# A change to a kernel

A Trainium2 kernel in raw Bass. Each change is traced through the code before it is run; then its result is given, and at the end why.

## The inputs

From the reference program:

~~~python
D_MODEL = 1024
BATCH = 1
SEQ = 512
DEPTH = 2
MIX_WIDTH = 2 * D_MODEL
HEAD_DIM = 64
BLOCK = 128
SWA_HEADS = (MIX_WIDTH // 4) // HEAD_DIM
SWA_KV_HEADS = SWA_HEADS // 4
SWA_WINDOW = 128
FOX_HEADS = (MIX_WIDTH // 4) // HEAD_DIM
SSM_HEAD_DIM = 64
SSM_HEADS = (MIX_WIDTH // 2) // SSM_HEAD_DIM
SSM_GROUPS = 2
SSM_STATE = 128
SSM_CONV = 4
SSM_CHUNK = 128
MEM_TOKENS = 256
MEM_HEADS = 4
MEM_HEAD_DIM = D_MODEL // MEM_HEADS
ROPE_THETA = 10000.0
EPS = 1e-6
NEG_INF = -1e30
SWA_W = SWA_HEADS * HEAD_DIM
SWA_KV_W = SWA_KV_HEADS * HEAD_DIM
FOX_W = FOX_HEADS * HEAD_DIM
SSM_W = SSM_HEADS * SSM_HEAD_DIM
SSM_BC_W = SSM_GROUPS * SSM_STATE
SSM_CONV_W = SSM_W + 2 * SSM_BC_W
IN_SPLITS = (SWA_W, SWA_KV_W, SWA_KV_W, SWA_W,
             FOX_W, FOX_W, FOX_W, FOX_HEADS, FOX_W,
             SSM_W, SSM_CONV_W, SSM_HEADS)
IN_W = SWA_W + 2 * SWA_KV_W + SWA_W + 4 * FOX_W + FOX_HEADS + SSM_W + SSM_CONV_W + SSM_HEADS
GRID_W = 64
CTX_LEN = 256
NA_HEADS = 6
def setup_inputs(seed=0):
    out = dict(first_inputs(seed))
    for name, value in second_inputs(seed + 1).items():
        if name != "x":
            out[name + "_2"] = value
    return out
def setup_inputs(seed=0):
    import zlib
    import numpy as np
    out = dict(_drawn_inputs(seed))
    spreads = {}
    factors = {'swa_sinks': 8.0,
     'ssm_norm_w': 2.934,
     'norm_xq_w': 8.0,
     'norm_mem_w': 8.0,
     'ctx_2': 2.879,
     'na_q_norm_2': 8.0,
     'na_k_norm_2': 8.0,
     'na_rpb_2': 6.704,
     'hg_norm_2': 2.961}
    for name, (base, spread) in spreads.items():
        noise = np.random.default_rng([zlib.crc32(name.encode()), seed]).standard_normal(out[name].shape)
        drawn = base * np.exp(spread * noise) if base else spread * noise
        out[name] = jnp.asarray(drawn.astype(out[name].dtype))
    for name, factor in factors.items():
        out[name] = (out[name] * factor).astype(out[name].dtype)
    return out
~~~

## The kernel

This version passes the check below. Parts that the changes do not touch are left out, as marked.

~~~python
import concourse.bass as bass
from concourse import mybir
from contextlib import ExitStack
import numpy as np
P = 128
D_MODEL, SEQ, DEPTH, MEM, CTX = 1024, 512, 2, 256, 256
KT = D_MODEL // P
ALL = SEQ + CTX
HD = 64
EPS = 1e-6
NEG = -1e30
GRID, NA_COLS, RPB_ROWS = 64, 16, 15
# ... lines 13 to 35 left out
def build(nc, names, out):
# ... lines 37 to 40 left out
    with ctx:
# ... lines 42 to 60 left out
        acc_o = sb("acc_o", ALL)
# ... lines 62 to 66 left out
        banks = [ctx.enter_context(nc.psum_tensor(f"bank{i}", [P, 512], f32)) for i in range(8)]
# ... lines 68 to 74 left out
        def sem(name):
            return ctx.enter_context(nc.semaphore(name))
        w_loaded = [sem(f"w_loaded{i}") for i in range(RING + 12)]
        tokens_turned = sem("tokens_turned")
        tokens_stored = sem("tokens_stored")
        slots_ready = sem("slots_ready")
        rows_in = [sem(f"rows_in{n}") for n in range(3)]
        w_turn = sem("w_turn")
        x_in = [sem(f"x_in{i}") for i in range(4)]
        first_consts_in = sem("first_consts_in")
        params_in = sem("params_in")
        rest_in = sem("rest_in")
        out_done = sem("out_done")
        ctx_in = sem("ctx_in")
        table_in = sem("table_in")
        table_room = sem("table_room")
        cond_ready = sem("cond_ready")
        mod_rows_ready = sem("mod_rows_ready")
        one_hot_ready = sem("one_hot_ready")
        gather_read = sem("gather_read")
        zeros_made = sem("zeros_made")
        zeros_stored = sem("zeros_stored")
        rows_scaled = sem("rows_scaled")
        rows_added = sem("rows_added")
        sums_in = sem("sums_in")
        quarters_ready = sem("quarters_ready")
        one_hot_read = sem("one_hot_read")
        scaled_ready = sem("scaled_ready")
        gates_ready = sem("gates_ready")
        inputs_read = sem("inputs_read")
# ... lines 105 to 110 stand in the diff
        product_done = sem("product_done")
        result_ready = sem("result_ready")
        full_for_act, full_for_dve = sem("full_for_act"), sem("full_for_dve")
        freed_by_act, freed_by_dve = sem("freed_by_act"), sem("freed_by_dve")
        act_step, dve_step = sem("act_step"), sem("dve_step")
        squares_ready = sem("squares_ready")
        root_ready = sem("root_ready")
        head_ready = sem("head_ready")
        conv_full = sem("conv_full")
        conv_freed = sem("conv_freed")
        operand_ready = sem("operand_ready")
        max_ready = sem("max_ready")
        exp_ready = sem("exp_ready")
        prob_ready = sem("prob_ready")
        act_input = sem("act_input")
        act_output = sem("act_output")
        raw_ready = sem("raw_ready")
        head_done = sem("head_done")
        memory_read = sem("memory_read")
        UNITS = {"swa": 10, "fox": 17, "ssm": 20, "mod": 48, "out1": 16, "mem": 32,
                 "na": 15, "hgrn": 15, "out2": 8, "moe": 1 + N_EXPERTS * EXPERT_UNITS}
        PHASES = list(UNITS)
        ORDER = [(1, l, p) for l in range(DEPTH) for p in PHASES[:6]] + [(2, l, p) for l in range(DEPTH) for p in PHASES[6:]]
        OUT_ROOM, TOKEN_ROOM, INPUT_ROOM = range(RING, RING + 6), range(RING + 6, RING + 8), range(RING + 8, RING + 12)
        def room(slot):
            if slot < RING:
# ... lines 137 to 164 left out
        class Engine:
# ... lines 166 to 170 left out
            def notify(self, s):
                self.done[s.name] = self.done.get(s.name, 0) + 1
                self.eng.sem_inc(s, 1)
            def link(self, ins, s=None, wait=True):
                s = s or self.step
                self.done[s.name] = self.done.get(s.name, 0) + 1
                ins.then_inc(s, 1)
                if wait:
                    self.eng.wait_ge(s, self.done[s.name])
# ... lines 180 to 344 left out
        N_CH = ALL // P
        FLOW = ([4, 5, 0, 1, 2, 3], [5, 4, 3, 2, 1, 0])
        PASSES = [(p, d) for p in range(HG_PAIRS) for d in range(2)]
        def chunk_ends(p, d):
            return hg_a[d][:, p, :].rearrange("p (c n) -> p c n", c=N_CH)[:, :, P - 1 if d == 0 else 0]
# ... lines 350 to 352 left out
        def key_difference(eng, i):
            p, d = PASSES[i]
            by = lambda v: v.rearrange("p (c n) -> p c n", c=N_CH)
            ends = chunk_ends(p, d).rearrange("p (c n) -> p c n", n=1).to_broadcast([P, N_CH, P])
# ... lines 357 to 378 left out
        def wanted(l, chunk):
            return need_ctx(l) or chunk < T // P
# ... lines 381 to 432 left out
        hidden_t = [v.rearrange("p (k s) -> p k s", k=4) for v in (rstd[:, 0:512], flat(12032, 512), acc_o[:, 0:512])]
# ... lines 434 to 458 left out
        def pe_second(pe, me, claim, freed, all_read, mm, weights, project, project_tokens, quarter_squares, add_quarters, attention, unit):
            def project2(b, src, reader="act", fresh=False, parts=range(2)):
# ... lines 461 to 463 left out
                for s in parts:
# ... lines 465 to 470 left out
                    ins.then_inc(full_for_act if reader == "act" else full_for_dve, 1)
            def tokens2(b, src, grid=None):
# ... lines 473 to 475 left out
                for j in range(6):
# ... lines 477 to 482 left out
                    if j in (3, 5):
                        ins.then_inc(full_for_act, 1)
# ... lines 485 to 493 left out
            def hgrn(l):
                def head_sums(p):
                    pe.wait_ge(squares_ready, me.nth(squares_ready))
                    for s in parts_of(l):
                        claim(4 + s, "act")
                        mm(banks[4 + s][:, 0:(T, CTX)[s]], cst(C_HEADS), head_norm_at(l)[p][0][:, SPANS[s]], True,
                           True).then_inc(full_for_act, 1)
                for i, (p, d) in enumerate(PASSES):
                    scaled = level_sets(l)[i % 2]
                    pe.wait_ge(operand_ready, me.nth(operand_ready))
                    for s in range(2):
# ... lines 505 to 508 left out
                        ins.then_inc(full_for_act, 1)
# ... lines 510 to 512 left out
                    for ci in range(N_CH + 1):
                        if ci < N_CH:
                            c = FLOW[d][ci]
                            cs = slice(c * P, (c + 1) * P)
                            if wanted(l, c):
                                for n in range(8):
                                    for hh in range(2):
                                        r, b = slice(hh * 64, hh * 64 + 64), 2 * hh + n // 4
                                        if n % 4 == 0:
                                            claim(b, "product")
                                            made[c, hh, n // 4] = freed["product"]
                                        a, bb = ((scaled[n][r, cs], scaled[n][r, cs]) if n < 7 else
                                                 (hg_z[r, 3 * d + p, cs], hg_q[r, p, cs]))
                                        ins = mm(banks[b][:, n % 4 * P:(n % 4 + 1) * P], a, bb, True, True)
                                        if n % 4 == 3:
                                            ins.then_inc(full_for_dve, 1)
                                        if len(made) == 1:
                                            ins.then_inc(keys_read, 1)
                        if ci < N_CH - 1:
                            if ci == 0:
                                pe.wait_ge(freed_by_act, keys_by_token)
                            claim(6 + ci % 2, "state")
                            for hh in range(2):
                                of = slice(hh * HD, hh * HD + HD)
                                ins = mm(banks[6 + ci % 2][of, 0:HD], k_tok[:, c * P + hh * HD:c * P + hh * HD + HD],
                                         hg_v[:, c, p * P + hh * HD:p * P + hh * HD + HD], True, True)
                            ins.then_inc(full_for_dve, 1)
                        if ci == 0 and i in (2, 4):
                            head_sums(p - 1)
                        if ci >= 1:
                            c = FLOW[d][ci - 1]
                            cs = slice(c * P, (c + 1) * P)
                            b = 4 + (ci - 1) % 2
                            if not wanted(l, c):
# ... lines 547 to 553 stand in the diff
                            for n in range(4):
                                for hh in range(2):
                                    of = slice(hh * HD, hh * HD + HD)
                                    if n == 0:
                                        if ci >= 2:
                                            mm(banks[b][of, 0:P], states[(ci - 1) % 2][of, :], q_exp[of, cs], True, False)
                                        pe.wait_ge(product_done, made[c, hh, 1])
                                    ins = mm(banks[b][of, 0:P], hg_v[:, c, p * P + hh * 64:p * P + hh * 64 + 64],
# ... lines 562 to 568 stand in the diff
                w = weights()
                for s in range(1 + both):
                    claim(s, "act")
                    for k in range(KT):
                        tile_ready()
                        of = slice(32 * (k % 4), 32 * (k % 4) + 32)
                        ins = mm(banks[s][of, 0:(T, CTX)[s]], w[:, k, 0:32], h[:, k, SPANS[s]], k < 4, k >= 4)
                        if s == 0 and k == 0:
                            ins.then_inc(w_turn, 1)
                    ins.then_inc(full_for_act, 1)
                parts_read = freed["act"]
                def turn_tokens(groups):
                    for n in groups:
                        b, j, g = 4 + n % 4, n // 2, n % 2
                        claim(b, "act")
                        for k in range(4):
                            ins = nc.tensor.transpose(banks[b][:, k * P:(k + 1) * P], h[:, 4 * g + k, j * P:(j + 1) * P],
                                                      ident)
                        ins.then_inc(full_for_act, 1)
                turn_tokens(range(2))
                pe.wait_ge(freed_by_act, parts_read)
                claim(2, "dve")
                for j in range(n_tok):
                    ins = mm(banks[2][:, j * 16:j * 16 + 16], logit_parts[:, j * P:(j + 1) * P], cst(C_EXPERTS, 16), True, True)
                ins.then_inc(full_for_dve, 1)
                turn_tokens(range(2, 6))
                pe.wait_ge(operand_ready, me.nth(operand_ready))
                for s in range(1 + both):
# ... lines 597 to 601 left out
                    ins.then_inc(full_for_dve, 1)
# ... lines 603 to 609 left out
                ins.then_inc(full_for_dve, 1)
                all_read("act")
                def slot_tokens():
# ... lines 613 to 619 left out
                    ins.then_inc(full_for_dve, 1)
                def turn_rows():
                    at["rows"] = at.get("rows", 0) + 1
                    for n in range(2 * (2 + both)):
# ... lines 624 to 630 left out
                        ins.then_inc(full_for_act, 1)
                    return freed["act"]
                def transpose_one_hots(q):
                    for n in [*(n for n, _ in spread_of(both, q)), *[2] * both]:
# ... lines 635 to 638 left out
                        ins.then_inc(full_for_act, 1)
                def scatter(q, written):
                    for f in range(KT):
# ... lines 642 to 647 left out
                        ins.then_inc(full_for_dve, 1)
                        yield
                def expert_pass(what, operand, rounds, reader, between=None):
                    base = first_bank[what]
                    groups = slot_groups(both)
                    for r in range(rounds):
                        w = []
                        for g, (bank, wide, members) in enumerate(groups):
                            if r == 0:
                                claim(base + bank, None)
                            while len(w) <= members[-1]:
                                w.append(weights(2))
                            for kk in range(2):
                                for n, e in enumerate(members):
                                    k = 2 * r + kk
                                    ins = mm(banks[base + bank][wide * n:wide * n + wide, :], operand(e, k, wide),
                                             w[e][:, kk, :], k == 0, k == 2 * rounds - 1)
                                    if n == 0 and kk == 0 and (g == 0 or bank == 1):
                                        ins.then_inc(w_turn, 1 if g == 0 else 2)
                                    elif n == 0 and kk == 1 and bank == 1:
                                        ins.then_inc(w_turn, 1)
                            if r == rounds - 1:
                                ins.then_inc(full_for_act if reader == "act" else full_for_dve, 1)
                                claim(base + bank, reader)
# ... lines 672 to 683 left out
                def transpose_hidden():
                    for n, (m, _, _) in enumerate(slot_groups(both)):
# ... lines 686 to 690 left out
                        ins.then_inc(full_for_act, 1)
# ... lines 692 to 728 left out
                for f in range(KT):
# ... lines 730 to 736 left out
                    ins.then_inc(full_for_dve, 1)
                pe.wait_ge(sums_in, 16)
                for f in range(KT):
# ... lines 740 to 746 left out
                    ins.then_inc(full_for_dve, 1)
            def second_layer(l):
                norms()
                def head_sum(n):
                    pe.wait_ge(squares_ready, me.nth(squares_ready))
                    for s in head_parts(l, n):
                        claim(4 + s, "act")
                        mm(banks[4 + s][:, 0:(T, CTX)[s]], cst(C_HEADS), head_sq[n][:, SPANS[s]], True,
                           True).then_inc(full_for_act, 1)
                def rotation(n):
                    pe.wait_ge(head_ready, me.nth(head_ready))
                    for s in head_parts(l, n):
                        claim(6 + s, "dve")
                        mm(banks[6 + s][:, 0:(T, CTX)[s]], cst(C_ROT2), (na_q if n < 3 else na_k)[:, n % 3, SPANS[s]],
                           True, True).then_inc(full_for_dve, 1)
# ... lines 762 to 809 left out
        def act_second(act, me, A, bank_full, evacuate, squares, quarters, deviations, logs, attention):
            def await_input():
                act.wait_ge(act_input, me.nth(act_input))
            def norms(l, shift, both=True, fresh=True):
# ... lines 814 to 825 left out
                for s in range(1 + both):
                    for k in range(KT):
                        await_input()
                        o = h[:, k, SPANS[s]]
                        if s == both and k == KT - 1:
                            me.link(A(o, o, ACT.Identity, bias=modc(l, shift, k, s)))
                            me.notify(operand_ready)
                        else:
                            me.link(A(o, o, ACT.Identity, bias=modc(l, shift, k, s)), operand_ready, wait=False)
            def evacuate2(b, dst, func=ACT.Copy, parts=range(2), **kw):
                for s in parts:
                    evacuate(dst[:, SPANS[s]], banks[b + s][:, 0:(T, CTX)[s]], func, **kw)
            def evacuate_tokens(b, dst, n):
                for s in range(2):
                    m = (4, 2)[s]
                    evacuate(dst[:, 4 * s:4 * s + m, n * P:(n + 1) * P],
# ... lines 842 to 847 left out
                    me.link(A(lbv[:, 6:12], lbv[:, 6:12], ACT.Ln, bias=1.0))
                act.wait_ge(freed_by_act, me.done["freed_by_act"])
                e = hg_a[d][:, :, :]
                me.link(A(e, hg_z[:, 3 * d:3 * d + 3, :], ACT.Abs))
                me.link(A(e, e, ACT.Exp, scale=-1.0))
                me.link(A(e, e, ACT.Ln, bias=1.0), act_output, wait=False)
            def gate_keys(d):
                await_input()
                k = hg_z[:, 3 * d:3 * d + 3, :]
                me.link(A(k, k, ACT.Exp), act_output, wait=False)
                for n in range(3):
                    await_input()
                    e = hg_tmp[(3 * d + n) % 4]
                    me.link(A(e, e, ACT.Abs))
                    me.link(A(e, e, ACT.Exp, scale=-1.0))
                    me.link(A(e, e, ACT.Ln, bias=1.0), act_output, wait=False)
            def exponentials(l, i):
                w = slice(0, width(l))
                def difference():
                    if i == 0:
                        await_input()
                    else:
                        act.wait_ge(differences_ready, me.nth(differences_ready))
                difference()
                me.link(A(k_exp, k_exp, ACT.Exp), key_exp_ready if i else act_output, wait=False)
                for n in range(7):
# ... lines 874 to 879 stand in the diff
                    me.link(A(head_norm_at(l)[p][0][:, w], acc_o[:, w], ACT.Square), squares_ready, wait=False)
                def head_deviations(p):
                    o = head_norm_at(l)[p][1]
                    for s in parts_of(l):
                        bank_full()
                        me.link(A(o[:, SPANS[s]], banks[4 + s][:, 0:(T, CTX)[s]], ACT.Ln, scale=1.0 / HD, bias=EPS),
                                freed_by_act, wait=s == parts_of(l)[-1])
                    me.link(A(o[:, w], o[:, w], ACT.Exp, scale=-0.5), root_ready, wait=False)
                for i, (p, d) in enumerate(PASSES):
                    if i > 0:
                        await_input()
                    if i in (2, 4):
                        head_squares(p - 1)
                    me.link(A(q_exp[:, w], hg_a[d][:, p, w], ACT.Exp), wait=False)
                    me.link(A(last_dec, chunk_ends(p, d), ACT.Exp), act_output, wait=False)
                    for s in range(2):
                        m = (4, 2)[s]
                        evacuate(k_tok[:, 4 * s * P:(4 * s + m) * P], banks[4 + s][:, 0:m * P])
                    if i in (2, 4):
                        head_deviations(p - 1)
                    if i + 1 < len(PASSES):
                        exponentials(l, i + 1)
                await_input()
                head_squares(HG_PAIRS - 1)
                head_deviations(HG_PAIRS - 1)
            def experts(both):
                n_tok = 6 if both else 4
                for s in range(1 + both):
                    evacuate(logit_parts[:, SPANS[s]], banks[s][:, 0:(T, CTX)[s]])
                for n in range(2 * n_tok):
# ... lines 910 to 913 left out
                    evacuate(h_tok[:, j, g * 512:(g + 1) * 512], banks[4 + n % 4][:, :])
                    if g:
                        act.wait_ge(freed_by_act, me.done["freed_by_act"])
                        me.notify(tokens_turned)
                def gathered_out(q):
                    for n in range(6 if both else 4):
                        bank_full()
                        g = slice(4 * (n % 2), 4 * (n % 2) + 4)
                        bank = banks[6 + n % 2][:, :]
                        if n < 4:
                            me.link(A(gathered[q % 2][n // 2][:, :, g, 0:CAP].rearrange("p e k s -> p k e s"),
                                      bank.rearrange("p (k e s) -> p k e s", k=4, e=2), ACT.Copy), freed_by_act, wait=False)
                        else:
                            quad = bank.rearrange("p (k e s) -> p k e s", k=4, e=4)
# ... lines 928 to 931 left out
                    me.notify(gather_read)
                def gate_out(q):
                    for m, _, _ in slot_groups(both):
                        bank_full()
                        me.link(A(hidden[m], banks[first_bank["gate", q] + m][:, :], ACT.Silu), freed_by_act)
                        me.notify(act_output)
                def hidden_out():
                    for n, (m, _, _) in enumerate(slot_groups(both)):
                        evacuate(hidden_t[m], banks[6 + n % 2][:, :].rearrange("p (k s) -> p k s", k=4))
                def spread_out(q):
                    for n, o in spread_of(both, q):
                        evacuate(o, banks[6 + n][:, :])
                    if both:
                        evacuate(spread_c[q], banks[6][:, 0:CTX])
                    me.notify(one_hot_read)
                def down_out(q, half):
                    cols = slice(half * 512, half * 512 + 512)
                    for m, _, _ in slot_groups(both):
                        o = out_c[:, q, cols] if m == 2 else out_e[:, 2 * q + m, cols]
                        evacuate(o, banks[first_bank[f"down{half}", q] + m][:, :])
# ... lines 952 to 954 left out
                for q in range(N_QUADS):
# ... lines 956 to 963 left out
                    if both and q + 1 < N_QUADS:
                        act.wait_ge(freed_by_act, me.done["freed_by_act"])
                        me.notify(rows_scaled)
            def second_layer(l):
                logs()
                norms(l, 0, True, l == 0)
                def head_deviations(n):
                    w = slice(0, width(l) if n < 3 else ALL)
                    for s in head_parts(l, n):
                        bank_full()
# ... lines 974 to 1009 left out
                me.notify(inputs_read)
# ... lines 1011 to 1022 left out
        def dve_second(dve, me, V, bank_full, await_, norm, attention):
# ... lines 1024 to 1032 left out
            def add_gated(l, gate, order, both):
                for n in range(KT):
                    for s in range(1 + both):
                        bank_full()
                        o = x[:, n, SPANS[s]]
                        me.link(V.scalar_tensor_tensor(out=o, in0=banks[order(n) + s][:, 0:(T, CTX)[s]],
                                                       scalar=modc(l, gate, n, s), in1=o, op0=ALU.mult, op1=ALU.add),
                                freed_by_dve)
                    if n % 2:
                        me.notify(act_input)
            def conv(l):
                z, at = conv_in, (1, T + 3)
                me.link(V.memset(z, 0.0))
                for n in range(6):
                    for s in parts_of(l):
                        bank = banks[7][:, 0:(T, CTX)[s]]
                        zz = z[:, at[s]:at[s] + (T, CTX)[s]]
                        await_(conv_full)
                        if n % 3 == 0:
                            me.link(V.tensor_copy(zz, bank), conv_freed)
                        elif n % 3 == 1:
                            me.link(V.tensor_tensor(zz, zz, bank, ALU.mult), conv_freed)
                        else:
# ... lines 1056 to 1064 left out
                            me.link(V.tensor_tensor(o, o, bank, ALU.mult), conv_freed)
                        yield
            def head_norms(l):
# ... lines 1068 to 1075 left out
                for n in range(6):
                    for s in head_parts(l, n):
                        t = (na_q if n < 3 else na_k)[:, n % 3, SPANS[s]]
                        tmp, turned = acc_o[:, SPANS[s]], rstd[:, SPANS[s]]
                        bank_full()
                        bank = banks[6 + s][:, 0:(T, CTX)[s]]
                        if n < 3:
                            me.link(V.scalar_tensor_tensor(out=tmp, in0=bank, scalar=HD ** -0.5, in1=sin[:, SPANS[s]],
                                                           op0=ALU.mult, op1=ALU.mult), freed_by_dve)
                            me.link(V.scalar_tensor_tensor(out=turned, in0=t, scalar=HD ** -0.5, in1=cos[:, SPANS[s]],
                                                           op0=ALU.mult, op1=ALU.mult))
                        else:
                            me.link(V.tensor_tensor(tmp, bank, sin[:, SPANS[s]], ALU.mult), freed_by_dve)
# ... lines 1089 to 1094 left out
                me.notify(operand_ready)
            def gates(l):
# ... lines 1097 to 1100 left out
                me.notify(act_input)
# ... lines 1102 to 1110 left out
                for d in range(2):
# ... lines 1112 to 1123 left out
                    for n in range(3):
# ... lines 1125 to 1128 left out
                        for c in range(N_CH):
# ... lines 1130 to 1134 left out
                me.notify(gates_ready)
            def hgrn(l):
# ... lines 1137 to 1150 left out
                def normed(p):
                    await_(root_ready)
                    me.link(V.scalar_tensor_tensor(out=acc_o[:, w], in0=acc_o[:, w], scalar=par2(l, B_HGN),
                                                   in1=head_norm_at(l)[p][1][:, w], op0=ALU.mult, op1=ALU.mult))
                    me.link(V.tensor_tensor(mix[:, 3 + p, w], mix[:, 3 + p, w], acc_o[:, w], ALU.mult))
# ... lines 1156 to 1162 left out
                for i, (p, d) in enumerate(PASSES):
# ... lines 1164 to 1167 left out
                    for ci in range(N_CH + 1):
                        here = ci < N_CH and wanted(l, FLOW[d][ci])
                        def product(k):
                            hh, half = k % 2, k // 2
                            if half:
                                dve.wait_ge(product_done, me.done[product_done.name] - 1)
                            me.link(V.copy_predicated(level_sums[d][(ci + 1) % 2][:, hh * 512:(hh + 1) * 512],
                                                      masks[:, half * 512:(half + 1) * 512],
                                                      banks[2 * hh + half][:, :]), product_done, wait=False)
                        if here:
                            for k in range(3):
                                bank_full()
                                product(k)
                            fourth_full = me.nth(full_for_dve)
                        last_full, state_full = state_full, me.nth(full_for_dve) if ci < N_CH - 1 else None
                        if last_full:
                            c = FLOW[d][ci - 1]
                            dve.wait_ge(full_for_dve, last_full)
                            of_chunk = banks[6 + (ci - 1) % 2][:, 0:HD]
                            if ci == 1:
                                me.link(V.tensor_copy(states[1], of_chunk), state_ready)
                            else:
                                me.link(V.scalar_tensor_tensor(out=states[ci % 2], in0=states[(ci - 1) % 2],
                                                               scalar=last_dec[:, c:c + 1], in1=of_chunk, op0=ALU.mult,
                                                               op1=ALU.add), state_ready)
                        if here and ci == 0:
                            dve.wait_ge(full_for_dve, fourth_full)
                            product(3)
                        if ci == 0:
                            await_(act_output)
# ... lines 1198 to 1210 stand in the diff
                            product(3)
                        if ci >= 1 and i + 1 < len(PASSES):
                            level(i + 1, ci - 1)
                            if ci == N_CH:
                                level(i + 1, ci)
                    me.notify(act_input)
                normed(HG_PAIRS - 1)
                me.notify(operand_ready)
            def choose(both):
                me.link(V.memset(left, -1.0))
                bank_full()
                n_tok = 6 if both else 4
                v3 = lambda v: v.rearrange("p (j e) -> p j e", j=6)[:, 0:n_tok, :]
                b3 = lambda v: v[:, 0:n_tok].rearrange("p (j e) -> p j e", e=1).to_broadcast([P, n_tok, 16])
                me.link(V.reduce_max(row_max[:, 0:n_tok], v3(banks[2][:, 0:96]), AX.X))
                me.link(V.tensor_tensor(v3(aff), v3(banks[2][:, 0:96]), b3(row_max), ALU.subtract), freed_by_dve)
                me.notify(act_input)
                await_(act_output)
                me.link(V.reduce_sum(row_sum[:, 0:n_tok], v3(aff), AX.X))
                me.link(V.reciprocal(row_sum[:, 0:n_tok], row_sum[:, 0:n_tok]))
                me.link(V.tensor_tensor(v3(aff), v3(aff), b3(row_sum), ALU.mult), operand_ready)
                for s in range(1 + both):
                    rows = CTX_ROWS if s else slice(0, 16)
                    bank_full()
                    me.link(V.tensor_copy(left[rows, 0:(T, CTX)[s]], banks[s][rows, 0:(T, CTX)[s]]), freed_by_dve)
                for n in range(CAP // 8):
# ... lines 1237 to 1243 left out
                bank_full()
                me.link(V.tensor_copy(rank_tok[:, 0:n_tok * 16], banks[2][:, 0:n_tok * 16]), freed_by_dve)
# ... lines 1246 to 1253 left out
            def chosen_tokens(q, both):
                n = 2 + both
                bank_full()
                found = banks[6][:, 0:5 * n].rearrange("p (n v) -> p n v", v=5)
                me.link(V.tensor_copy(slot_tok[:, 3 * q:3 * q + n].rearrange("p (n v) -> p n v", v=1), found[:, :, 0:1]))
                me.notify(slots_ready)
# ... lines 1260 to 1267 left out
                me.notify(freed_by_dve)
            def experts(l, both):
# ... lines 1270 to 1275 left out
                def scattered(q):
                    for f in range(KT):
                        bank_full()
                        o = x[:, f, 0:T]
                        me.link(V.scalar_tensor_tensor(out=o, in0=banks[2 + 3 * (f % 2)][:, :], scalar=modc(l, 5, f, 0),
                                                       in1=o, op0=ALU.mult, op1=ALU.add), freed_by_dve)
                        if q == N_QUADS - 1:
                            me.notify(result_ready)
                        yield
                earlier = iter(())
                for q in range(N_QUADS):
# ... lines 1287 to 1290 left out
                    for m, _, _ in slot_groups(both):
                        await_(act_output)
                        bank_full()
                        me.link(V.scalar_tensor_tensor(out=hidden[m], in0=hidden[m], scalar=slot_val[:, 3 * q + m:3 * q + m + 1],
                                                       in1=banks[first_bank["up", q] + m][:, :], op0=ALU.mult, op1=ALU.mult),
                                freed_by_dve)
                        me.notify(operand_ready)
# ... lines 1298 to 1309 left out
                if both:
                    for s in (1, 0):
                        for n in range(KT):
                            bank_full()
                            o = x[:, n, SPANS[s]]
                            me.link(V.scalar_tensor_tensor(out=o, in0=banks[2 * (n % 2) + s][:, 0:(T, CTX)[s]],
                                                           scalar=modc(l, 5, n, s), in1=o, op0=ALU.mult, op1=ALU.add),
                                    freed_by_dve)
                            if s == 0 and n % 2:
                                me.notify(act_input)
            def second_layer(l):
                me.notify(table_room)
# ... lines 1322 to 1403 left out
        def _(pe):
# ... lines 1405 to 1407 left out
            free_sem = {"act": freed_by_act, "dve": freed_by_dve, "exp": exp_ready, "raw": raw_ready, "state": state_ready, "product": product_done, "conv": conv_freed}
            full_sem = {"act": full_for_act, "dve": full_for_dve}
            unit = [0]
            def claim(b, freer):
                if b in last_reader:
                    pe.wait_ge(*last_reader.pop(b))
                if freer is None:
                    return
                freed[freer] += 1
                last_reader[b] = (free_sem[freer], freed[freer])
# ... lines 1418 to 1451 left out
            def quarter_squares(b, tile, n):
# ... lines 1453 to 1458 left out
                ins.then_inc(full_for_act, 1)
            def add_quarters(b, n, at=0):
                pe.wait_ge(quarters_ready, me.nth(quarters_ready))
                claim(b, None)
                mm(banks[b][:, 0:n], cst(C_ONES), quarter_sums[:, at:at + n], True, True).then_inc(full_for_act, 1)
            def in_pieces(n_units, per, rhs, lhs=None, token_major=()):
                for n in range(n_units):
# ... lines 1466 to 1468 left out
                    for piece in range(per):
# ... lines 1470 to 1481 left out
                        if piece == per - 1:
                            ins.then_inc(full_for_act, 1)
                            claim(b, "act")
                        yield
            def attention(units, scores_in, turned, beside=None, out_banks=(6, 7)):
# ... lines 1487 to 1489 left out
                for i in range(len(us) + 2):
                    if i < len(us):
# ... lines 1492 to 1497 left out
                        for n in range(len(u["subs"][0]["steps"])):
                            for sub in u["subs"]:
# ... lines 1500 to 1503 left out
                                if last:
                                    ins.then_inc(full_for_dve, 1)
                    if beside is not None:
                        next(beside, None)
                    if 1 <= i <= len(us):
                        u = us[i - 1]
                        nb = u["nk"] // P
                        for c in range(0, 2 * nb, 4):
# ... lines 1512 to 1521 left out
                            ins.then_inc(full_for_act, 1)
# ... lines 1523 to 1525 left out
                    if i >= 2:
# ... lines 1527 to 1538 left out
                        if u["closes"]:
                            ins.then_inc(full_for_dve, 1)
# ... lines 1541 to 1546 left out
            def first_layer(l):
# ... lines 1548 to 1552 left out
                for n in range(10):
                    if 2 <= n < 7:
                        pe.wait_ge(freed_by_act, projected[n - 2])
                        claim(4 + n % 2, "dve")
                        mm(banks[4 + n % 2][:, :], cst(C_ROT1), flat((n - 2) * T, T), True, True).then_inc(full_for_dve, 1)
# ... lines 1558 to 1579 left out
                ins.then_inc(full_for_dve, 1)
                pe.wait_ge(operand_ready, me.nth(operand_ready))
                for c in range(CHUNKS):
                    for g in range(2):
# ... lines 1584 to 1588 left out
                        ins.then_inc(full_for_dve, 1)
                for g in range(2):
# ... lines 1591 to 1594 left out
                    ins.then_inc(full_for_act, 1)
                for g in range(2):
# ... lines 1597 to 1601 left out
                    ins.then_inc(full_for_dve, 1)
                all_read("act")
                for c in range(CHUNKS - 1):
                    for g in range(2):
                        pe.wait_ge(operand_ready, me.nth(operand_ready))
                        claim(1 + g, "dve")
                        mm(banks[1 + g][:, :], b_tok[:, g * CHUNKS + c, :], xs_dec[:, (2 * c + g) % 2, :],
                           True, True).then_inc(full_for_dve, 1)
                def broadcast_sums(hh):
# ... lines 1611 to 1615 left out
                    mm(banks[b][:, :], one.to_broadcast([16, P]), acs[FD, :], True, True).then_inc(full_for_act, 1)
                def mod_unit(n):
# ... lines 1618 to 1629 left out
                    if n % 4 == 3:
                        ins.then_inc(full_for_act, 1)
                def add_mod_rows(q):
# ... lines 1633 to 1636 left out
                    if q == 2:
                        ins.then_inc(full_for_act, 1)
# ... lines 1639 to 1642 left out
                for t in range(HEADS // 2):
# ... lines 1644 to 1659 left out
                    ins.then_inc(full_for_dve, 1)
# ... lines 1661 to 1673 left out
                ins.then_inc(full_for_dve, 1)
# ... lines 1675 to 1700 left out
        def _(act):
            me = Engine(act, act_step)
            A = nc.scalar.activation
            def bank_full():
                act.wait_ge(full_for_act, me.nth(full_for_act))
            def evacuate(o, i, func=ACT.Copy, **kw):
                bank_full()
                me.link(A(o, i, func, **kw), freed_by_act, wait=False)
# ... lines 1709 to 1717 left out
            def quarters(b, n, at=0):
                bank_full()
                me.link(A(quarter_sums[:, at:at + n], banks[b][:, 0:n], ACT.Copy), freed_by_act)
                me.notify(quarters_ready)
            def deviations(b, o, copies):
                bank_full()
                me.link(A(o, banks[b][:, 0:o.shape[-1]], ACT.Ln, scale=1.0 / (D_MODEL * copies), bias=EPS))
                me.link(A(o, o, ACT.Exp, scale=-0.5), root_ready, wait=False)
            def attention(units, scores_in, turned, project_out=None, n_beside=0, per=1):
                us = list(units)
                turn = 0
                for i in range(len(us) + 1):
# ... lines 1730 to 1740 left out
                    if i >= 1:
                        u = us[i - 1]
                        nb = u["nk"] // P
                        for c in range(0, 2 * nb, 4):
# ... lines 1745 to 1747 left out
                            evacuate(turned(i - 1, c, m), banks[b][:, 0:m * P])
# ... lines 1749 to 1752 left out
            def fox_inputs(l, n):
                bank = banks[2 + n % 2]
                if n == 0:
                    bank_full()
                    me.link(A(gates[0:72, :], bank[0:72, :], ACT.Identity, bias=par1(l, A_GATE, rows=slice(0, 72))), freed_by_act)
# ... lines 1758 to 1761 left out
                elif n < 5:
                    evacuate(flat(3072 + (n - 1) * T, T), bank[:, :], scale=HD ** -0.5)
                elif n < 9:
                    evacuate(flat(5120 + (n - 5) * T, T), bank[:, :])
                elif n < 13:
                    evacuate(tiles(7168, 4, T)[:, :, (n - 9) * P:(n - 8) * P],
                             bank[:, :].rearrange("p (j n) -> p j n", j=4))
                else:
                    evacuate(y[:, n - 9, :], bank[:, :], ACT.Silu)
            def first_layer(l):
# ... lines 1772 to 1775 left out
                for n in range(10):
                    if n < 4:
                        evacuate(flat(n * T, T), banks[n % 4][:, :], scale=HD ** -0.5)
                    elif n < 6:
                        evacuate(flat(2048 + (n - 4) * T, T), banks[n % 4][:, :])
                    else:
                        evacuate(y[:, n - 6, :], banks[n % 4][:, :], ACT.Silu)
# ... lines 1783 to 1790 left out
                attention(fox_units(), scores_in, turned,
                          lambda n: evacuate(y[:, 8 + n, :], banks[2 + n % 2][:, :], ACT.Silu), 8, 2)
# ... lines 1793 to 1796 left out
                for n in range(12):
                    bank_full()
# ... lines 1799 to 1805 left out
                for g in range(2):
                    evacuate(b_tok[:, g * 4:g * 4 + 4, :], banks[g][:, :].rearrange("p (c n) -> p c n", c=4))
                act.wait_ge(act_input, me.nth(act_input))
                me.link(A(small[:, 192:320], small[:, 192:320], ACT.Exp), act_output, wait=False)
                def mod_rows_out(t):
                    for g in mod_groups_of(t):
                        bank_full()
                        me.link(A(mod_rows[g % 4], banks[2 + g % 2][:, :], ACT.Copy), freed_by_act)
                        me.notify(mod_rows_ready)
                for hh in range(HEADS):
                    bank_full()
# ... lines 1817 to 1822 left out
                bank_full()
                me.link(A(mod_sums, banks[7][:, :], ACT.Copy), freed_by_act)
                me.notify(mod_rows_ready)
# ... lines 1826 to 1834 left out
                for n in range(8):
                    evacuate(flat(4096 + n * MEM, MEM), banks[n % 4][:, 0:MEM])
                quarters(5, T)
                for n in range(8):
                    if n == 1:
                        deviations(5, rstd[:, 0:T], 32)
                    evacuate(tiles(6144, 2, D_MODEL)[:, :, n * P:(n + 1) * P],
                             banks[n % 4][:, 0:MEM].rearrange("p (j n) -> p j n", j=2))
                for n in range(8):
                    evacuate(flat(n * T, T), banks[n % 4][:, :], scale=(D_MODEL // 4) ** -0.5)
# ... lines 1845 to 1847 left out
            act_second(act, me, A, bank_full, evacuate, squares, quarters, deviations, logs, attention)
        @block.vector
        def _(dve):
            me = Engine(dve, dve_step)
            V = nc.vector
            def bank_full():
                dve.wait_ge(full_for_dve, me.nth(full_for_dve))
# ... lines 1855 to 1862 left out
            def attention(units, scores_in, between=None, beside=None, beside_at=(), out_banks=(6, 7)):
# ... lines 1864 to 1866 left out
                for i in range(len(us) + 2):
# ... lines 1868 to 1870 left out
                    if i < len(us):
                        u = us[i]
                        nk, j = u["nk"], 2 * (i % 2)
                        for s, sub in enumerate(u["subs"]):
                            bank_full()
                            m = nmax[:, j + s:j + s + 1]
                            if "local" in u:
                                at, found = u["local"], POS_BIG
                                if at:
                                    found = sinkp[:, j + s:j + s + 1]
                                    me.link(V.tensor_tensor_reduce(scores_in(i, s)[:, 0:at], banks[2 * s][:, 0:at], sub["mask"],
                                                                   -1.0, POS_BIG, ALU.add, ALU.min, found), freed_by_dve)
                                me.link(V.tensor_tensor_reduce(scores_in(i, s)[:, at:nk], banks[2 * s + 1][:, 0:CTX],
                                                               zero_col.to_broadcast([P, CTX]), -1.0, found, ALU.add, ALU.min,
                                                               m), freed_by_dve)
                                me.notify(max_ready)
                            elif "sink" in sub:
                                me.link(V.tensor_tensor_reduce(scores_in(i, s)[:, 0:nk], banks[s][:, 0:nk], sub["mask"], -1.0,
                                                               neg_sink[:, sub["sink"]:sub["sink"] + 1], ALU.add, ALU.min, m),
                                        freed_by_dve)
                                me.notify(max_ready)
# ... lines 1892 to 1905 left out
                    if i >= 2 and us[i - 2]["closes"]:
                        u = us[i - 2]
                        bank_full()
                        for n in range(u["slots"]):
                            bank = banks[out_banks[(out_n + n) % len(out_banks)]]
                            if u["gate"] is not None:
                                me.link(V.tensor_tensor(y[:, u["gate"], :], bank[:, :], y[:, u["gate"], :], ALU.mult),
                                        freed_by_dve)
                            else:
                                d = u["dest"][n]
                                src = u["source"](bank[:, :]) if "source" in u else bank[:, 0:d.shape[-1]]
                                me.link(V.tensor_copy(d, src), freed_by_dve)
# ... lines 1918 to 1922 left out
            def first_layer(l):
# ... lines 1924 to 1927 left out
                for n in range(5):
                    at = flat(n * T if n < 4 else 2048, T)
                    bank_full()
                    me.link(V.tensor_tensor(gtmp, banks[4 + n % 2][:, :], sin, ALU.mult), freed_by_dve)
                    me.link(V.tensor_tensor(at, at, cos, ALU.mult))
                    me.link(V.tensor_tensor(at, at, gtmp, ALU.add))
                me.notify(operand_ready)
# ... lines 1935 to 1963 left out
                me.notify(operand_ready)
# ... lines 1965 to 1967 left out
                me.notify(act_input)
# ... lines 1969 to 1982 left out
                me.notify(operand_ready)
                bank_full()
                me.link(V.tensor_copy(tok, banks[4][:, 0:192]), freed_by_dve)
# ... lines 1986 to 1992 left out
                for c in range(CHUNKS):
                    for g in range(2):
                        bank_full()
                        me.link(V.tensor_tensor(by_head(xs_tok[:, c, g * T:(g + 1) * T]), by_head(banks[(2 * c + g) % 4][:, :]),
                                                per_head(tok, c, g), ALU.mult), freed_by_dve, wait=False)
                lower = cst(C_LOWER).rearrange("p (a n) -> p a n", a=1).to_broadcast([P, 4, P])
                for g in range(2):
                    bank_full()
                    me.link(V.tensor_tensor(cbm[:, g, :].rearrange("p (c n) -> p c n", c=4),
                                            banks[(0, 3)[g]][:, :].rearrange("p (c n) -> p c n", c=4), lower,
                                            ALU.mult), freed_by_dve)
                await_(act_output)
                dve.wait_ge(freed_by_dve, me.done["freed_by_dve"])
# ... lines 2006 to 2011 left out
                for n in range(6):
                    c, g = n // 2, n % 2
                    bank_full()
                    s = prev[:, c, g * T:(g + 1) * T]
                    if c == 0:
                        me.link(V.tensor_copy(s, banks[1 + g][:, :]), freed_by_dve)
                    else:
                        me.link(V.tensor_tensor(by_head(s), by_head(prev[:, c - 1, g * T:(g + 1) * T]),
                                                per_head(chunk_decay, c, g), ALU.mult))
                        me.link(V.tensor_tensor(s, s, banks[1 + g][:, :], ALU.add), freed_by_dve)
                    if n + 2 < 6:
                        decayed(n + 2)
                def pair_out(t):
                    bank_full()
                    me.link(V.scalar_tensor_tensor(out=gtmp, in0=xbc[:, t, :], scalar=par1(l, A_SKIP + t),
                                                   in1=banks[4 + t % 2][:, :], op0=ALU.mult, op1=ALU.add), freed_by_dve)
# ... lines 2028 to 2043 left out
                me.notify(act_input)
                norm(y[:, 8:16, :], y[:, 8:16, :], lambda k: par1(l, A_SSM + k), slice(0, T))
                bank_full()
                by_unit = banks[4][:, :].rearrange("p (n j r) -> p j n r", n=4, j=4)
                for q in range(3):
                    me.link(V.tensor_tensor(modv[l][:, 32 * q:32 * q + 32].rearrange("p (j n s) -> p j n s", j=4, n=4),
                                            by_unit[:, :, :, 2 * q:2 * q + 2],
                                            par2(l, B_MOD + 16 * q, 16).rearrange("p (j n s) -> p j n s", j=4, n=4).to_broadcast(
                                                [P, 4, 4, 2]), ALU.add), freed_by_dve if q == 2 else None)
                def added(n):
                    bank_full()
                    me.link(V.tensor_tensor(x[:, n, 0:T], x[:, n, 0:T], banks[n % 4][:, :], ALU.add), freed_by_dve)
                    if n % 2:
                        me.notify(act_input)
# ... lines 2058 to 2060 left out
                me.notify(memory_read)
# ... lines 2062 to 2065 left out
                me.notify(operand_ready)
# ... lines 2067 to 2075 left out
            dve_second(dve, me, V, bank_full, await_, norm, attention)
# ... lines 2077 to 2248 left out
~~~

## The check

Each version is built for the chip and then run in the instruction-level simulator with its race detector on. The run must end, and the outputs must be finite and agree with the reference within bounds. A version can fail by a data race, a semaphore race, a deadlock, NaN or inf, wrong values, a read of memory that it has not written, or a refusal by the build. The simulator fills memory that was never written with NaN and refuses most reads of bytes that still belong to an earlier tile. The race detector takes semaphore waits and drains, with what follows from them, as order. Queue order serves between TensorE's matmuls and transposes, except in the row-tile case below; on another engine it does not order a compute instruction's write after an earlier compute instruction's read, whatever the distance. It also counts as data races, when nothing orders them, two engines on one PSUM bank and 32-partition quadrant, reads included; two matmuls from different row tiles of one tiling mode into one bank and quadrant; and two Pool instructions in which different Q7 cores both read or both write the same 16 partitions, the cores being counted from each operand's start partition. A wait on an engine's compute instruction covers its earlier compute instructions. Most reads of SBUF or PSUM bytes last written under another tensor's name are refused, padding included.

## Change 1, to the kernel above

~~~diff
--- before.py
+++ after.py
@@ -105,6 +105,7 @@
         differences_ready = sem("differences_ready")
         keys_read = sem("keys_read")
         key_exp_ready = sem("key_exp_ready")
+        head_normed = sem("head_normed")
         levels_read = sem("levels_read")
         sums_zeroed = sem("sums_zeroed")
         state_ready = sem("state_ready")
@@ -547,7 +548,7 @@
                                 if ci >= 2:
                                     me.nth(state_ready)
                                 continue
-                            claim(b, "dve")
+                            claim(b, "dve" if d else "act")
                             if ci >= 2:
                                 pe.wait_ge(state_ready, me.nth(state_ready))
                             at = level_sums[d][ci % 2]
@@ -562,7 +563,7 @@
                                              at[:, (4 * hh + n) * P:(4 * hh + n + 1) * P], ci == 1 and n == 0, n == 3)
                                     if ci == N_CH and hh == 0 and n == 0:
                                         ins.then_inc(levels_read, 1)
-                            ins.then_inc(full_for_dve, 1)
+                            ins.then_inc(full_for_dve if d else full_for_act, 1)
                 head_sums(HG_PAIRS - 1)
             def experts(both):
                 n_tok = 6 if both else 4
@@ -874,6 +875,11 @@
                     difference()
                     level = level_sets(l)[i % 2][n][:, w]
                     me.link(A(level, level, ACT.Exp), act_output, wait=False)
+                    if i % 2 and n < N_CH and wanted(l, FLOW[0][n]):
+                        c = FLOW[0][n]
+                        if i > 1:
+                            act.wait_ge(head_normed, 2 * l + i // 2)
+                        evacuate(acc_o[:, c * P:(c + 1) * P], banks[4 + n % 2][:, 0:P])
             def hgrn(l):
                 w = slice(0, width(l))
                 def head_squares(p):
@@ -1198,13 +1204,12 @@
                             me.link(V.tensor_tensor(q_exp[:, w], q_exp[:, w], hg_q[:, p, w], ALU.mult))
                             if i in (2, 4):
                                 normed(p - 1)
+                                me.notify(head_normed)
                         if ci >= 1 and wanted(l, FLOW[d][ci - 1]):
                             c = FLOW[d][ci - 1]
                             o, bank = acc_o[:, c * P:(c + 1) * P], banks[4 + (ci - 1) % 2][:, 0:P]
-                            bank_full()
-                            if d == 0:
-                                me.link(V.tensor_copy(o, bank), freed_by_dve)
-                            else:
+                            if d:
+                                bank_full()
                                 me.link(V.tensor_tensor(o, o, bank, ALU.add), freed_by_dve)
                         if here and ci > 0:
                             dve.wait_ge(full_for_dve, fourth_full)
~~~

### Trace

**Step 1. The hunks.**
- A semaphore `head_normed` is added.
- PE claims accumulator bank `b = 4 + (ci-1) % 2` for "act" when `d` is 0, for "dve" when `d` is 1.
- PE's closing increment of a chunk output goes to `full_for_act` for d=0.
- `exponentials(l, i)`, odd `i`, evacuates banks 4/5 into `acc_o` for n = 0..5, behind a `head_normed` wait when i > 1.
- DVE notifies `head_normed` after `normed(p - 1)`, and loses its d=0 `bank_full` and `tensor_copy`.

**Step 2. Do the banks and chunks agree?** `PASSES` alternates d, so pass i has d = i % 2. ACT calls `exponentials(l, i + 1)` inside pass i, so an odd argument means an even pass, d=0, the right `FLOW[0]`. PE at ci writes chunk `FLOW[0][ci-1]` to bank 4+(ci-1)%2. ACT at n uses `FLOW[0][n]` and bank 4+n%2, that is n = ci-1. First trip: ci=1, n=0, chunk 4, bank 4. Middle: ci=4, n=3, chunk 1, bank 5. Last: ci=6, n=5, chunk 3, bank 5. Both sides skip unwanted chunks by `wanted`; without ctx, chunks 4 and 5 drop out on both. The last even pass is i=4, and `i + 1 < len(PASSES)` holds, so no pass is left unevacuated.

**Step 3. Do the ACT counts agree?** PE's "act" claims in pass i run: two `k_tok` transposes, then `head_sums(p - 1)` at ci=0 for i in (2, 4), then outputs at ci=1..6. ACT consumes: two `k_tok` evacuations, `head_deviations(p - 1)`, then `exponentials`. The order matches for both `full_for_act` and `freed_by_act`; `head_deviations` increments `freed_by_act` once per part. In d=1 passes the claim and increment remain DVE's. `last_reader` carries the semaphore per bank, so a bank passing from ACT to DVE waits on the right one.

**Step 4. Do the DVE counts agree?** PE's DVE increments at d=0 per ci are now four products and one state. DVE consumes three `bank_full()`, `fourth_full = me.nth(full_for_dve)`, and `state_full`, the last only for ci < 5. At d=1 the output's increment follows the state's, and DVE's `bank_full()` follows `state_full`. Both lists agree.

**Step 5. Which orders did the removed `bank_full` supply?** DVE formerly learned that PE had finished output ci before going to ci+1.
- `level_sums[0][ci % 2]`, read by output ci, is rewritten by products at ci+1. Those first wait for PE products of ci+1, issued after output ci. The Trainium skill's tensor engine page says matmuls start and complete in program order, so this wait covers the reads.
- `states[(ci-1) % 2]`, read by output ci, is rewritten at DVE ci+1. `last_full` alone is the state matmul of PE ci, issued before output ci, and does not cover it. However, `if here:` runs its three `bank_full()` earlier in ci+1, and those cover it. At ci+1=5, chunk 3 is always wanted. At ci=6, `last_full` is None, so nothing is written. Without ctx, ci=0 and 1 are not `here`, but outputs 1 and 2 are skipped too; output 3 reads `states[0]`, rewritten at ci=4 behind products. Ordered.
- In the next pass `states[1]` is written after the state matmul of its ci=0, later than every output of the earlier pass.

**Step 6. Who protects `q_exp` at the pass boundary?** Output ci=6 reads `q_exp`; ACT overwrites it at the start of pass i+1. The old path went through DVE's final wait and `act_input`. Now ACT itself has done the `bank_full` of n=5, chunk 3, wanted in both layers, before leaving `exponentials`. DVE multiplies `q_exp` only after `await_(act_output)`. `last_dec` is read only by DVE, whose linked instructions precede `act_input`.

**Step 7. Does DVE see ACT's `acc_o` write before the d=1 add?** The add `V.tensor_tensor(o, o, bank, ALU.add)` starts at ci=1 of pass i+1, after `await_(act_output)` at ci=0. That count is met by `last_dec`'s Exp, issued on ACT after all evacuations; by the check's rule a wait on it covers earlier ACT instructions. `wait=False` on the evacuation does no harm here.

**Step 8. Can ACT overwrite `acc_o` too early?** In passes 2 and 4 there are two earlier readers: ACT's `head_squares` and DVE's `normed`. ACT's own queue does not order write after read, so a semaphore is needed. ACT waits `2 * l + i // 2`: l=0 gives 1 (i=3) and 2 (i=5); l=1 gives 3 and 4. DVE notifies at passes 2 and 4 of each layer, totals 1, 2, 3, 4. The notify follows linked instructions with a DVE wait, so the reads are complete. `normed` awaits `root_ready`, from an ACT instruction later than the squares, so the squares are covered transitively.

For i=1 there is no such wait. ACT's n=0 follows `differences_ready` from DVE's `level(1, 0)` at ci=1, behind DVE's earlier linked uses of `acc_o` in `head_norms` and the preceding layer's final `normed`. The bodies that use `acc_o` as `hidden_t` are partly left out; they belong to the preceding expert phase, and DVE awaits results downstream of it. No unordered access shows.

**Step 9. Can it deadlock?** ACT at n waits for `level(i+1, n)`, issued at the end of DVE ci=n+1, then for PE output n+1. PE output n+1 needs products of DVE ci=n, the state of ci=n, and bank 4+n%2 freed by ACT n-2. DVE ci=n+1 needs PE products n+1, which precede output n+1, and no evacuation of n or later in the printed lines. Example n=2: PE output 3 waits on ACT n=0, which needs PE output 1; all earlier. The first `head_normed` wait needs `root_ready`, which ACT issues before `exponentials`. PE's next-pass transposes wait for ACT n=4 and 5, which need PE outputs 5 and 6 of the pass before. No cycle appears. The body of `level` is left out; a wait there on an older level's Exp would still point backwards.

**Step 10. Legality and banks.** ACT reads PSUM and writes SBUF across 128 partitions with a Copy. At d=0 only ACT reads banks 4/5 and PE writes after claims; at d=1 only DVE reads the outputs. `N_CH`, `FLOW` and `wanted` are defined in the enclosing scope. One more semaphore is added; the `RING` count is left out, so the total cannot be formed.

**Step 11. Weighing.** The riskiest new access is ACT's write of `acc_o` in passes 2 and 4, closed by `act.wait_ge(head_normed, 2 * l + i // 2)`; next is `states` reuse, closed by the three product `bank_full()`. Remaining risk is in unseen `level` and zeroing lines that may have leaned on DVE's removed wait. The forecast is a pass.

Verdict before the run: it passes the check (chance of passing: 86 in 100).

### Result

The version passed the check. It also gave the right result on a Trainium2 chip.

## Why change 1 passed

A near version failed with a data race:

~~~text
RaceCondition: Single-core race (core 0)
WRITE(acc_o) without proper synchronization with prior op READ(acc_o) which is DVE instruction #1624, but this WRITE is only synchronized with DVE instructions through #1621.
Prior Instruction I-21247 : DVE TensorTensor wait:S[dve_step]>=640 out=[dt.float32@y_sb_set+2304:[[8192, 128], [1, 768]]] in=[dt.float32@y_sb_set+2304:[[8192, 128], [1, 768]], dt.float32@acc_o_set:[[768, 128], [1, 768]]] op=AluOpType.mult  update:S[dve_step]++1
[cut]
~~~

From that version to this one:

~~~diff
--- before.py
+++ after.py
@@ -106,4 +106,5 @@
         keys_read = sem("keys_read")
         key_exp_ready = sem("key_exp_ready")
+        head_normed = sem("head_normed")
         levels_read = sem("levels_read")
         sums_zeroed = sem("sums_zeroed")
@@ -877,4 +878,6 @@
                     if i % 2 and n < N_CH and wanted(l, FLOW[0][n]):
                         c = FLOW[0][n]
+                        if i > 1:
+                            act.wait_ge(head_normed, 2 * l + i // 2)
                         evacuate(acc_o[:, c * P:(c + 1) * P], banks[4 + n % 2][:, 0:P])
             def hgrn(l):
@@ -1202,4 +1205,5 @@
                             if i in (2, 4):
                                 normed(p - 1)
+                                me.notify(head_normed)
                         if ci >= 1 and wanted(l, FLOW[d][ci - 1]):
                             c = FLOW[d][ci - 1]
~~~

The likeliest break was ACT's new write of `acc_o` while DVE's `normed(p - 1)` still reads it. `act.wait_ge(head_normed, 2 * l + i // 2)` keeps it right: targets 1 and 2 in layer 0, 3 and 4 in layer 1, matching `me.notify(head_normed)` in passes 2 and 4.

The near version lacks that semaphore. Its message names a DVE multiply reading `acc_o` and updating a y region, 768 wide. That fits `mix[:, 3 + p, w]` times `acc_o[:, w]` in `normed`, in the layer that needs the context.

The unordered write is likely the evacuation at n=0. PE output ci=1 reads no `q_exp`; it waits on `product_done`, so it reaches DVE only as far as `product(3)` at ci=0. Three DVE instructions follow in the code: the `q_exp` multiply and the two of `normed`. That fits synchronisation through #1621 against a read at #1624. From ci=2, `state_ready` adds a later DVE point.

The rule comes from the message and the check: a write needs a semaphore path from the earlier read on another engine. The old `V.tensor_copy(o, bank)` stood on DVE, after `normed`'s linked instructions, whose waits ordered it.

The trace in hindsight. Step 8 decided it: the wait targets and notify totals recount to 1, 2, 3, 4.

One support in step 8 fails: "ACT's n=0 follows `differences_ready` from DVE's `level(1, 0)` at ci=1". That route would put the analogous later write after `normed`, yet the message gives order only through #1621. For i=1 the printed order comes instead from PE's `product_done` wait, met by DVE's `product(3)`, which follows the earlier linked uses. The conclusion stands.

Step 9 makes the same slip in "ACT at n waits for `level(i+1, n)`, issued at the end of DVE ci=n+1": by the message that wait does not bring DVE's ci=1 to ACT at n=0. Its finding of no cycle is borne out by the run. Steps 8 and 9 rested on the left-out body of `level`. The recounts in steps 2 to 5 hold. The result settles the doubts about deadlock and about waits lost with the removed `bank_full`.

To carry over. When an evacuation moves from one engine to another, list the old engine's earlier reads of the destination and find a semaphore path from the last of them to the new write, at the first trip especially, where the producing matmul waits for least.
